# A change to a kernel

A Trainium2 kernel in raw Bass. Each change is traced through the code before it is run; then its result is given, and at the end why.

## The inputs

From the reference program:

~~~python
D_MODEL = 1024
BATCH = 1
SEQ = 512
DEPTH = 1
CHUNK = 64
N_LEFT_CHUNKS = 8
BAND = (N_LEFT_CHUNKS + 1) * CHUNK
HEAD_DIM = 64
N_HEADS_A = 8
N_HEADS_B = 8
WIDTH_A = N_HEADS_A * HEAD_DIM
WIDTH_B = N_HEADS_B * HEAD_DIM
POOL_WINDOWS = (2, 4, 8, 16)
N_POOL_GROUPS = len(POOL_WINDOWS)
POOL_GROUP_DIM = D_MODEL // 8
WIDTH_C = N_POOL_GROUPS * POOL_GROUP_DIM
N_BRANCHES = 3
MAX_REL_DIST = 2 * CHUNK
REL_TABLE = MAX_REL_DIST + CHUNK
D_FF = 2816
CONV_WIDTH = 3
Q_BLOCK = 128
EPS = 1e-6
IN_SIZES = (WIDTH_A, WIDTH_A, WIDTH_A, WIDTH_B, WIDTH_B, WIDTH_B, WIDTH_C,
            N_BRANCHES * D_MODEL)
IN_COLS = sum(IN_SIZES)
IN_SPLITS = [int(v) for v in np.cumsum(IN_SIZES)[:-1]]
kernel_name = "hybrid_chunk_causal_gated_branches"
_drawn_inputs = setup_inputs
def setup_inputs(seed: int = 0) -> dict:
    key = jax.random.key(seed)
    ks = jax.random.split(key, 20)
    f32 = jnp.float32
    n = lambda k, shape, s: jax.random.normal(k, shape, f32) * s
    L = DEPTH
    return {
        "x": n(ks[0], (BATCH, SEQ, D_MODEL), 1.0),
        "norm_mix": 1.0 + n(ks[1], (L, D_MODEL), 0.05),
        "w_in": n(ks[2], (L, D_MODEL, IN_COLS), D_MODEL ** -0.5),
        "b_gate": n(ks[3], (L, N_BRANCHES * D_MODEL), 0.1),
        "q_norm_a": 1.0 + n(ks[4], (L, HEAD_DIM), 0.05),
        "k_norm_a": 1.0 + n(ks[5], (L, HEAD_DIM), 0.05),
        "rel_bias_a": n(ks[6], (L, N_HEADS_A, REL_TABLE), 0.5),
        "w_pool": n(ks[7], (L, N_POOL_GROUPS, POOL_GROUP_DIM, POOL_GROUP_DIM), POOL_GROUP_DIM ** -0.5),
        "pool_scale": 1.0 + n(ks[8], (L, WIDTH_C), 0.1),
        "w_branch_a": n(ks[9], (L, WIDTH_A, D_MODEL), WIDTH_A ** -0.5),
        "w_branch_b": n(ks[10], (L, WIDTH_B, D_MODEL), WIDTH_B ** -0.5),
        "w_branch_c": n(ks[11], (L, WIDTH_C, D_MODEL), WIDTH_C ** -0.5),
        "w_out": n(ks[12], (L, D_MODEL, D_MODEL), D_MODEL ** -0.5),
        "norm_ffn": 1.0 + n(ks[13], (L, D_MODEL), 0.05),
        "w_up": n(ks[14], (L, D_MODEL, 2 * D_FF), D_MODEL ** -0.5),
        "conv_w": n(ks[15], (L, CONV_WIDTH, 2 * D_FF), CONV_WIDTH ** -0.5),
        "conv_b": n(ks[16], (L, 2 * D_FF), 0.02),
        "w_down": n(ks[17], (L, D_FF, D_MODEL), D_FF ** -0.5),
    }
def setup_inputs(seed=0):
    import zlib
    import numpy as np
    out = dict(_drawn_inputs(seed))
    spreads = {}
    factors = {'q_norm_a': 8.0, 'k_norm_a': 8.0, 'conv_b': 4.229}
    for name, (base, spread) in spreads.items():
        noise = np.random.default_rng([zlib.crc32(name.encode()), seed]).standard_normal(out[name].shape)
        drawn = base * np.exp(spread * noise) if base else spread * noise
        out[name] = __import__('jax').numpy.asarray(drawn.astype(out[name].dtype))
    for name, factor in factors.items():
        out[name] = (out[name] * factor).astype(out[name].dtype)
    return out
~~~

## The kernel

This version passes the check below. Parts that the changes do not touch are left out, as marked.

~~~python
import concourse.bass as bass
from concourse import mybir
from contextlib import ExitStack
FP32 = mybir.dt.float32
F32R = mybir.dt.float32r
ACT = mybir.ActivationFunctionType
ALU = mybir.AluOpType
P = 128
S = 512
TT = S // P
D = 1024
KD = D // P
HD = 64
# ... lines 14 to 19 left out
REL = 192
REL_ROW = 640
MASKED = -1e30
WINDOWS = (2, 4, 8, 16)
UNIT = KD * P
Q_A, K_A, V_A, Q_B, K_B, V_B, U_C, GATE = 0, 4, 8, 12, 16, 20, 24, 28
N_QK0 = 0
N_VA = 2
N_VB = 6
N_SLOT = 10
N_MERGE = N_SLOT + 4 * 8 + 2
N_OUT = N_MERGE + 3 * KD
N_UP = N_OUT + KD
N_DOWN = N_UP + 2 * KF
N_END = N_DOWN + KF
S_OFF = (896, 1024, 512, 0)
T_OFF = (0, 512, 1024, 896)
SCORES = 1280
# ... lines 38 to 44 stand in the diff
          w_branch_a, w_branch_b, w_branch_c, w_out, norm_ffn, w_up, conv_w, conv_b, w_down, out):
    ctx = ExitStack()
    with ctx:
        def sb(name, shape, dt=FP32):
            return ctx.enter_context(nc.sbuf_tensor(name, shape, dt))
        def sem(name):
            return ctx.enter_context(nc.semaphore(name))
# ... lines 52 to 56 left out
        w_raw = sb("w_raw", [P, 2, UNIT])
        w_hi = sb("w_hi", [P, 2, UNIT], F32R)
        w_lo = sb("w_lo", [P, 2, UNIT], F32R)
# ... lines 60 to 64 left out
        g_row = sb("g_row", [KD, P])
        g_mix = sb("g_mix", [P, KD])
        rows = sb("rows", [P, 2, P])
# ... lines 68 to 70 left out
        hstat = sb("hstat", [P, 2, 3, TT])
# ... lines 72 to 76 left out
        CW0, CW1, BG, GM, GF = (0, 0), (0, 44), (0, 88), (0, 112), (0, 120)
        CW2, CB, PSC, GQ, GK = (1, 0), (1, 44), (1, 88), (1, 92), (1, 93)
# ... lines 79 to 83 left out
        frow, = region(32, ("frow", [8, 2, REL_ROW], FP32))
        o_hi, o_lo, gates = region(0, ("o_hi", [P, 2 * KB, S], F32R), ("o_lo", [P, 2 * KB, S], F32R),
                                   ("gates", [P, 2 * KD, S], FP32))
        (v_a, v_b, bias_rev, pa1, qk_hi, qk_lo, pt_hi, pt_lo, vp_hi, vp_lo, pa0, qk_raw, sq, rn, nt) = region(
            64, ("v_a", [P, TT, WB], FP32), ("v_b", [P, TT, WB], FP32), ("bias_rev", [P, 2, S], FP32),
            ("pa1", [P, 3 * P * 8], FP32),
            ("qk_hi", [P, 2, S], F32R), ("qk_lo", [P, 2, S], F32R),
            ("pt_hi", [P, SCORES], F32R), ("pt_lo", [P, SCORES], F32R),
            ("vp_hi", [P, TT, P], F32R), ("vp_lo", [P, TT, P], F32R),
# ... lines 93 to 104 left out
        m_hi, m_lo, oc_hi, oc_lo, x_re, mg = region(
# ... lines 106 to 116 left out
        ps = ctx.enter_context(nc.psum_tensor("ps", [P, 8, S], FP32))
        frow_dram = nc.dram_tensor("rel_bias_rows", (8, REL_ROW), FP32, kind="Internal").ap()
        x_landed = [sem(f"x_landed{t}") for t in range(TT)]
        gmix_landed, gmix_in_psum, gmix_ready = sem("gmix_landed"), sem("gmix_in_psum"), sem("gmix_ready")
        rows_landed, rel_landed, bias_landed, frow_stored = (sem("rows_landed"), sem("rel_landed"),
                                                             sem("bias_landed"), sem("frow_stored"))
        wp_landed = sem("wp_landed")
        xre_landed = [sem("xre_landed0"), sem("xre_landed1")]
        w_landed = [sem("w_landed0"), sem("w_landed1")]
        hi_ready, lo_ready, unit_done = sem("hi_ready"), sem("lo_ready"), sem("unit_done")
        const_step, const_ready, rows_zero = sem("const_step"), sem("const_ready"), sem("rows_zero")
        par_in_psum, par_ready = sem("par_in_psum"), sem("par_ready")
        ssq_done, ln_done, exp0_done, tok_step, rstd_ready = (sem("ssq_done"), sem("ln_done"), sem("exp0_done"),
# ... lines 130 to 136 stand in the diff
        heads_step = sem("heads_step")
        refined, gain_ready = sem("refined"), sem("gain_ready")
        hat_ready, qk_hi_ready, qk_lo_ready = sem("hat_ready"), sem("qk_hi_ready"), sem("qk_lo_ready")
        s_done, negmax_ready, exp_done, recip_done, p_ready = (
            sem("s_done"), sem("negmax_ready"), sem("exp_done"), sem("recip_done"), sem("p_ready"))
# ... lines 142 to 145 left out
        pv_done, o_hi_ready, o_lo_ready = sem("pv_done"), sem("o_hi_ready"), sem("o_lo_ready")
        gate_stored = sem("gate_stored")
        u_init, u_stored, win_step, pl_step, pl_ready = (sem("u_init"), sem("u_stored"), sem("win_step"),
# ... lines 149 to 151 left out
        pl_hi_ready, pl_lo_ready, wp_hi_ready, wp_lo_ready = (sem("pl_hi_ready"), sem("pl_lo_ready"),
                                                              sem("wp_hi_ready"), sem("wp_lo_ready"))
# ... lines 154 to 158 left out
        x1_ready, x1_sq, x1_ss, h2_hi, h2_lo = (sem("x1_ready"), sem("x1_sq"), sem("x1_ss"), sem("h2_hi"), sem("h2_lo"))
# ... lines 160 to 166 left out
        block = ctx.enter_context(nc.Block())
# ... lines 168 to 174 stand in the diff
        win_v = w_in[0].rearrange("(k p) (j c) -> p k j c", p=P, c=P)
# ... lines 176 to 182 left out
        @block.sync
# ... lines 184 to 189 stand in the diff
                for i, src in enumerate(halves):
                    k, c = src.shape[1], src.shape[-1]
                    dst = w_raw[:, slot, i * k * c:(i + 1) * k * c].rearrange("p (k c) -> p k c", k=k)
                    sp.dma_start(dst, src).then_inc(w_landed[slot], 16)
            def cols(n, slot, view, j):
                load(n, slot, [view[:, 0:4, j, :], view[:, 4:8, j, :]])
            def values(n0, c0):
                for u in range(4):
# ... lines 198 to 203 stand in the diff
                b = N_SLOT + 4 * s
# ... lines 205 to 209 left out
            with sp.Fori(1, 3) as s:
                slot(s, s + (Q_A + 1), s + (K_A + 1))
            slot(3, Q_B, K_B)
            with sp.Fori(4, 7) as s:
# ... lines 214 to 217 left out
            sp.wait_ge(negmax_ready, 8 * TT)
# ... lines 219 to 224 stand in the diff
                    n = mm * 6 + (N_MERGE + 3 * i)
# ... lines 226 to 232 stand in the diff
            sp.dma_start(x_re[:, :, :], xw[:, 2:4, :]).then_inc(xre_landed[1], 16)
            with sp.Fori(1, KD // 2) as mm:
                for i in range(2):
                    cols(mm * 2 + (N_OUT + i), i, wo_v, mm * 2 + i)
            with sp.Fori(0, KF) as j:
                cols(j * 2 + N_UP, 0, wu_v, j)
                cols(j * 2 + (N_UP + 1), 1, wu_v, j + KF)
            with sp.Fori(0, KF // 2) as kk:
                for i in range(2):
                    load(kk * 2 + (N_DOWN + i), i, [wd_v[:, bass.ds(kk * 2 + i, 1), h, :] for h in range(2)])
            for b8 in range(8):
                sp.wait_ge(out_ready, b8 + 1)
                sp.dma_start(out_v[:, b8 // 2, b8 % 2, :], out_sb[:, b8, :]).then_inc(out_stored, 16)
            sp.wait_ge(out_stored, 8 * 16)
        @block.gpsimd
        def _(pool):
            pool.memset(rows[:, :, :], 0.0).then_inc(rows_zero, 1)
# ... lines 250 to 259 left out
            pool.affine_select(out=causal_b[:, :], in_=causal_b[:, :], compare_op=ALU.is_gt, fill=MASKED, base=0,
# ... lines 261 to 266 stand in the diff
            windows = bass.AP(frow_dram.tensor, 0, [[REL_ROW, 8], [1, P], [1, S]])
            def bias_load(hh, h):
                if not (isinstance(hh, int) and hh < 2):
                    pool.wait_ge(negmax_ready, hh * 4 - 4)
                pool.dma_start(bias_rev[:, h, :], windows[hh, :, :]).then_inc(bias_landed, 16)
                pool.wait_ge(bias_landed, hh * 16 + 16)
                pool.tensor_tensor(bias_rev[0:HD, h, 0:HD], masked[0:HD, 0, :], masked[0:HD, 1, :], ALU.add)\
                    .then_inc(bias_ready, 1)
            bias_load(0, 0)
            bias_load(1, 1)
# ... lines 277 to 281 left out
            newton(0, 0)
# ... lines 283 to 290 stand in the diff
                pool.wait_ge(u_stored, g + 1)
                src, width, n = u_pad[:, g, :], 1, 0
                if g >= 1:
                    pool.wait_ge(pl_ready, g)
                while width < w:
                    lo = 2 * width - 1
                    dst = win[:, n % 2, :]
                    ins = pool.tensor_tensor(dst[:, lo:16 + S], src[:, lo:16 + S],
                                             src[:, lo - width:16 + S - width], ALU.add)
                    src, width, n = dst, 2 * width, n + 1
# ... lines 301 to 313 left out
            with pool.Fori(2, KD // 2) as mm:
                for i in range(2):
                    pool.wait_ge(x1_ss, mm * 2 + (i - 1))
# ... lines 317 to 326 left out
        @block.scalar
# ... lines 328 to 343 stand in the diff
                    a.wait_ge(unit_done, n - 1)
                act(w_hi[:, slot, :], w_raw[:, slot, :], ACT.Copy).then_inc(hi_ready, 1)
            def hi_at(n, slot, half):
                a.wait_ge(w_landed[slot], half * 32 + 32)
                a.wait_ge(unit_done, n - 1)
                act(w_hi[:, slot, :], w_raw[:, slot, :], ACT.Copy).then_inc(hi_ready, 1)
            a.preload_act_table_set("natural_log_exp_and_others")
            a.wait_ge(const_ready, 1)
            for t in range(TT):
# ... lines 353 to 355 left out
                act(tok[:, 2, t:t + 1], tok[:, 0, t:t + 1], ACT.Ln, scale=1.0 / D, bias=eps[:, :]).then_inc(ln_done, 1)
# ... lines 357 to 367 stand in the diff
                a.wait_ge(unit_done, used)
                if prev:
                    a.wait_ge(qk_lo_ready, t - 1)
                act(qk_raw[:, i, :], ps[:, bank, :], ACT.Copy).then_inc(proj_raw, 1)
                act(sq[:, i, :], ps[:, bank, :], ACT.Square).then_inc(proj_sq, 1)
            def norm_a(t, i, bank):
                a.wait_ge(ss_done, t + 1)
                act(sq[:, i, :], ps[:, bank, :], ACT.Identity, scale=1.0 / HD, bias=eps[:, :]).then_inc(ms_done, 1)
# ... lines 376 to 379 left out
            def hat_hi(t, i):
                a.wait_ge(hat_ready, t + 1)
                act(qk_hi[:, i, :], qk_raw[:, i, :], ACT.Copy).then_inc(qk_hi_ready, 1)
# ... lines 383 to 389 left out
            after(N_VA + 1)
            hat_hi(0, 0)
            hat_hi(1, 1)
            after(N_VA + 2)
            after(N_VA + 3)
            act(v_a[:, :, :], ps[:, V_A_BANKS[0]:V_A_BANKS[0] + 4, :], ACT.Copy).then_inc(v_stored, 1)
# ... lines 396 to 405 stand in the diff
                    for i, (qt, c, n) in enumerate(segs()):
                        a.wait_ge(negmax_ready, hh * 4 + (i + 1))
                        act(pa[h][:, c:c + n], pa[h][:, c:c + n], ACT.Exp, scale=-1.0, bias=hstat[:, h, 0, qt:qt + 1],
                            accum_out=hstat[:, h, 1, qt:qt + 1]).then_inc(exp_done, 1)
                else:
                    a.wait_ge(s_done, s + 1)
                    a.wait_ge(t_done, hh - 1)
# ... lines 413 to 415 left out
            def vp_split_hi(s, v, pair, first):
# ... lines 417 to 419 left out
                act(vp_hi[:, :, :], v[:, :, cols], ACT.Copy).then_inc(vp_hi_ready, 1)
            def pt_split_hi(s, h, first):
                a.wait_ge(t_done, s * 2 + h + 1)
                if not first:
                    a.wait_ge(pv_done, s * 2 + h)
                flat = ps[:, HEAD[h]:HEAD[h] + 3, :].rearrange("p b c -> p (b c)")[:, 0:SCORES]
                act(pt_hi[:, :], flat, ACT.Copy).then_inc(pt_hi_ready, 1)
            def o_split_hi(s, h):
# ... lines 428 to 430 left out
                act(dst, ps[rowsl, HEAD[h], :], ACT.Copy).then_inc(o_hi_ready, 1)
            def gate_store(g, bank, used):
                a.wait_ge(unit_done, used)
                dst = gates[:, g, :]
                act(dst, ps[:, bank, :], ACT.Identity, bias=pcol(BG, g)).then_inc(gate_stored, 1)
            def slot(s, attn, proj):
                b = s * 4 + N_SLOT
                half = s * 2 + N_SLOT // 2
                first = isinstance(s, int) and s == 0
                if attn == "A":
                    vp_split_hi(s, v_a, s, first)
                    attn_probs(s, 0, attn)
                    attn_probs(s, 1, attn)
                else:
                    attn_probs(s, 0, attn)
# ... lines 446 to 458 stand in the diff
                elif proj == "B":
                    a.wait_ge(unit_done, b + 2)
                    act(qk_hi[:, 1, :], ps[:, PROJ[1], :], ACT.Copy).then_inc(qk_hi_ready, 1)
                hi_at(b + 3, 1, half + 1)
                o_split_hi(s, 0)
                pt_split_hi(s, 1, False)
                if proj == "A":
# ... lines 466 to 484 left out
            attn_probs(s, 0, "B")
            attn_probs(s, 1, "B")
            vp_split_hi(s, v_b, 3, False)
            def u_store(i, bank):
                a.wait_ge(unit_done, b + i + 1)
                if i == 0:
# ... lines 491 to 498 stand in the diff
            act(wp_hi[:, :, :], wp_raw[:, :, :], ACT.Copy).then_inc(wp_hi_ready, 1)
            o_split_hi(s, 0)
            pt_split_hi(s, 1, False)
            hi_at(b + 4, 0, half + 2)
            u_store(2, PROJ[0])
            o_split_hi(s, 1)
            hi_at(b + 5, 1, half + 2)
            u_store(3, PROJ[1])
            def pl_hi_split(g):
# ... lines 508 to 510 left out
                act(pl_hi[:, g % 2, :], pl[:, :], ACT.Copy).then_inc(pl_hi_ready, 1)
            def oc_split_hi(g):
                a.wait_ge(mix_done, g + 1)
                act(oc_hi[:, g, :], ps[:, MIX + g, :], ACT.Copy, scale=pcol(PSC, g)).then_inc(oc_hi_ready, 1)
            pl_hi_split(0)
            pl_hi_split(1)
            hi(b + 6, 0)
# ... lines 518 to 523 stand in the diff
            def merge(mm, i, first):
                m = mm * 2 + i
                n = mm * 6 + (N_MERGE + 3 * i)
                h3 = mm * 3
                for br in range(2):
                    g = gates[:, m + KD * br, :]
                    last = act(g, g, ACT.Sigmoid)
                last.then_inc(sig_ab, 1)
                hi_at(n + 2, i, h3 + ((N_MERGE + 3 * i + 2) // 2))
                hi_at(n + 3, 1 - i, h3 + ((N_MERGE + 3 * i + 3) // 2))
# ... lines 534 to 541 stand in the diff
            merge(0, 0, True)
            merge(0, 1, False)
            with a.Fori(1, KD // 2) as mm:
                merge(mm, 0, False)
                merge(mm, 1, False)
            a.preload_act_table_set("natural_log_exp_and_others")
            def xt_store(half_no):
                a.wait_ge(xre_t_done, half_no + 1)
                for i in range(4):
                    src = ps[:, 4 + i, :].rearrange("p (k t) -> p k t", k=2)
                    act(x_t[:, 2 * i:2 * i + 2, half_no * 256:half_no * 256 + 256], src, ACT.Copy)\
                        .then_inc(xt_stored, 1)
            def out_tile(m, i, h2):
                a.wait_ge(x1_ready, m + 1)
                x1m = x1_t[:, m, :]
                if not (isinstance(m, int) and m < 2):
                    a.wait_ge(x1_ss, m - 1)
                act(sq_x1[:, i, :], x1m, ACT.Square).then_inc(x1_sq, 1)
                hm = h_hi[:, m, :]
                act(hm, x1m, ACT.Copy, scale=pcol(GF, m)).then_inc(h2_hi, 1)
# ... lines 562 to 578 left out
            def x1_store(half_no):
                a.wait_ge(x1n_t_done, half_no + 1)
                for t in range(TT):
                    last = act(x1[:, t, half_no * S:half_no * S + S], ps[:, 4 + t, :], ACT.Copy)
# ... lines 583 to 616 left out
        def _(d):
            v = nc.vector
            def lo(n, slot):
                d.wait_ge(hi_ready, n + 1)
                v.tensor_tensor(w_lo[:, slot, :], w_raw[:, slot, :], r32(w_hi[:, slot, :]), ALU.subtract)\
                    .then_inc(lo_ready, 1)
# ... lines 623 to 625 left out
            v.memset(ones_heads[HD:P, HD:P], 1.0).then_inc(heads_step, 1)
# ... lines 627 to 639 left out
            lo(N_QK0, 0)
            d.wait_ge(gmix_ready, 1)
            for k in range(KD):
# ... lines 643 to 649 stand in the diff
            v.tensor_copy(frow[:, 0, 0:64], frow[:, 0, 64:65].to_broadcast([8, 64])).then_inc(frow_ready, 1)
            v.tensor_copy(frow[:, 0, 64 + REL:], frow[:, 0, 63 + REL:64 + REL].to_broadcast([8, REL_ROW - 64 - REL]))\
# ... lines 652 to 659 left out
                                       in1=nt[:, i, :], op0=ALU.mult, op1=ALU.mult).then_inc(hat_ready, 1)
            def hat_lo(t, i):
# ... lines 662 to 667 stand in the diff
            d.wait_ge(par_ready, 1)
            v.tensor_scalar(qk_gain[:, :], par[:, GQ[0], GQ[1]:GQ[1] + 2], -0.5, None, ALU.mult).then_inc(gain_ready, 1)
            d.wait_ge(gain_ready, 1)
            lo(N_VA + 1, 1)
            lo(N_VA + 2, 0)
            hat(0, 0)
            hat(1, 1)
            lo(N_VA + 3, 1)
            hat_lo(0, 0)
# ... lines 677 to 684 stand in the diff
            def softmax_logits(s, h):
                for qt, c, n in segs():
                    v.tensor_tensor_reduce(out=pa[h][:, c:c + n], in0=scores_of(h, c, n), in1=bias_rev[:, h, n - 1::-1],
                                           scale=-0.125, scalar=-MASKED, op0=ALU.add, op1=ALU.min,
# ... lines 689 to 698 stand in the diff
                hh = s * 2 + h
                d.wait_ge(keep_done, hh - 7)
                d.wait_ge(p_ready, hh)
                for qt, c, n in segs():
                    e = seg2(qt)
                    last = v.tensor_tensor_scan(rev(suffix, e, n), rev(keep[h], c, n), rev(keep[h], c, n), 1.0,
                                                ALU.mult, ALU.bypass)
                last.then_inc(scan_done, 1)
                d.wait_ge(scan_done, hh - 7)
                d.wait_ge(beta_done, hh - 7)
                for qt, c, n in segs():
                    e = seg2(qt)
                    last = v.tensor_tensor(pa[h][:, c:c + n], pa[h][:, c:c + n], suffix[:, e + 1:e + 1 + n], ALU.mult)
                last.then_inc(p_ready, 1)
# ... lines 713 to 719 left out
            def pt_split_lo(s, h):
                d.wait_ge(pt_hi_ready, s * 2 + h + 1)
                v.tensor_tensor(pt_lo[:, :], scores_of(h, 0, SCORES), r32(pt_hi[:, :]), ALU.subtract).then_inc(pt_lo_ready, 1)
            def o_split_lo(s, h):
# ... lines 724 to 726 left out
                v.tensor_tensor(o_lo[rw, at, :], ps[rw, HEAD[h], :], r32(o_hi[rw, at, :]), ALU.subtract)\
                    .then_inc(o_lo_ready, 1)
# ... lines 729 to 732 left out
            def slot(s, attn, proj):
                b = s * 4 + N_SLOT
                first = isinstance(s, int) and s == 0
                t = s * 2 + 2
                if attn == "A":
                    d.wait_ge(s_done, s + 1)
                    d.wait_ge(bias_ready, s * 2 + 2)
                    if not first:
# ... lines 741 to 744 left out
                    softmax_logits(s, 1)
# ... lines 746 to 759 stand in the diff
                o_split_lo(s, 0)
                pt_split_lo(s, 1)
                if proj == "A":
                    hat(t, 0)
                lo(b + 4, 0)
                if proj == "A":
# ... lines 766 to 775 left out
            for qt in range(TT):
                c = seg2(qt) + P * (qt + 1)
                last = v.memset(suffix[:, c:c + 1], 1.0)
            last.then_inc(suffix_init, 1)
            d.wait_ge(suffix_init, 1)
            with d.Fori(4, 7) as s:
                slot(s, "B", "B")
            s, b = 7, N_SLOT + 28
# ... lines 784 to 792 stand in the diff
            v.tensor_tensor_scan(inv[:, 1, :], inv[:, 0, :], inv[:, 0, :], 0.0, ALU.add, ALU.bypass).then_inc(inv_step, 1)
            d.wait_ge(inv_step, 2)
            v.reciprocal(inv[:, 2, :], inv[:, 1, :]).then_inc(inv_step, 1)
            d.wait_ge(wp_hi_ready, 1)
            v.tensor_tensor(wp_lo[:, :, :], wp_raw[:, :, :], r32(wp_hi[:, :, :]), ALU.subtract).then_inc(wp_lo_ready, 1)
            o_split_lo(s, 0)
            pt_split_lo(s, 1)
            lo(b + 4, 0)
# ... lines 801 to 804 left out
            def pooled(g):
# ... lines 806 to 810 left out
                v.scalar_tensor_tensor(out=pl[:, :], in0=sums[:, 16:], scalar=1.0 / w, in1=u_pad[:, g, 16:],
                                       op0=ALU.mult, op1=ALU.subtract).then_inc(pl_step, 1)
# ... lines 813 to 818 left out
                v.tensor_tensor(pl_lo[:, g % 2, :], pl[:, :], r32(pl_hi[:, g % 2, :]), ALU.subtract)\
                    .then_inc(pl_lo_ready, 1)
            def oc_split_lo(g):
                d.wait_ge(oc_hi_ready, g + 1)
                v.scalar_tensor_tensor(out=oc_lo[:, g, :], in0=ps[:, MIX + g, :], scalar=pcol(PSC, g),
                                       in1=r32(oc_hi[:, g, :]), op0=ALU.mult, op1=ALU.subtract).then_inc(oc_lo_ready, 1)
            pooled(0)
# ... lines 826 to 831 stand in the diff
                m = mm * 2 + i
                n = mm * 6 + (N_MERGE + 3 * i)
                bank = 4 * i
                gm = [gates[:, m + KD * br, :] for br in range(2)]
                lo(n + 2, i)
                if not first:
                    d.wait_ge(m_lo_ready, m)
                d.wait_ge(sig_ab, m + 1)
                d.wait_ge(unit_done, n + 1)
                v.tensor_tensor(mg[:, 0, :], ps[:, bank, :], gm[0], ALU.mult)
                v.tensor_tensor(mg[:, 1, :], ps[:, bank + 1, :], gm[1], ALU.mult).then_inc(mg_step, 1)
                d.wait_ge(mg_step, m * 3 + 1)
# ... lines 844 to 851 stand in the diff
                d.wait_ge(mg_step, m * 3 + 3)
                v.tensor_tensor(mg[:, 0, :], mg[:, 0, :], mg[:, 2, :], ALU.add).then_inc(mg_ready, 1)
                lo(n + 4, i)
                d.wait_ge(m_hi_ready, m + 1)
                at = m
                v.tensor_tensor(m_lo[:, at, :], mg[:, 0, :], r32(m_hi[:, at, :]), ALU.subtract).then_inc(m_lo_ready, 1)
            merge(0, 0, True)
            merge(0, 1, False)
            with d.Fori(1, KD // 2) as mm:
                merge(mm, 0, False)
                merge(mm, 1, False)
            def out_tile(m, bank):
                d.wait_ge(unit_done, m + (N_OUT + 1))
                at = m
                v.tensor_tensor(x1_t[:, at, :], ps[:, bank, :], x_t[:, at, :], ALU.add).then_inc(x1_ready, 1)
            def h2_split_lo(m):
                d.wait_ge(h2_hi, m + 1)
# ... lines 869 to 885 stand in the diff
            d.wait_ge(ffn_step, 1)
# ... lines 887 to 913 left out
            def a_split(k, slot):
                d.wait_ge(a_hi_ready, k + 1)
                src = act_sb[:, k, :]
# ... lines 917 to 932 left out
        def _(pe):
# ... lines 934 to 938 left out
            def tile_of(n, slot, bank, channels_ready=None, midway=None):
                pe.wait_ge(lo_ready, n + 1)
                for k in range(KD):
                    c = slice(k * P, k * P + P)
                    if channels_ready is not None:
                        pe.wait_ge(channels_ready, k + 1)
                    if midway is not None and k == KD // 2:
                        midway()
                    last = product(ps[:, bank, :], w_hi[:, slot, c], w_lo[:, slot, c], h_hi[:, k, :], h_lo[:, k, :],
                                   k == 0, k == KD - 1)
                last.then_inc(unit_done, 1)
            pe.wait_ge(const_ready, 1)
            pe.wait_ge(gmix_landed, 16)
            nc.tensor.transpose(ps[:, 0, 0:KD], g_row[:, :], ident[0:KD, 0:KD]).then_inc(gmix_in_psum, 1)
            pe.wait_ge(gmix_ready, 1)
            for t in range(TT):
# ... lines 955 to 961 stand in the diff
            for t in range(2):
                last = nc.tensor.transpose(ps[:, PAR_BANK, t * P:t * P + P], rows[:, t, :], ident[:, :])
            last.then_inc(par_in_psum, 1)
            def values(n0, banks, u):
                pe.wait_ge(lo_ready, n0 + u + 1)
                for kk in range(2):
                    k = 2 * u + kk
                    for t in range(TT):
                        c = slice(kk * WB, kk * WB + WB)
# ... lines 971 to 976 stand in the diff
                mm3(ps[:, bank, :], ones_heads[:, :], sq[:, i, :], start=True, stop=True).then_inc(ss_done, 1)
            values(N_VA, V_A_BANKS, 0)
# ... lines 979 to 981 left out
            for u in range(1, 4):
                values(N_VA, V_A_BANKS, u)
# ... lines 984 to 986 left out
            def scores(s, attn):
                for qt, c, n in segs():
                    q = slice(qt * P, qt * P + P)
                    dst = [ps[:, HEAD[h]:HEAD[h] + 3, :].rearrange("p b c -> p (b c)")[:, c:c + n] for h in range(2)]
                    for i, (a_q, a_k) in enumerate(((qk_hi, qk_lo), (qk_lo, qk_hi), (qk_hi, qk_hi))):
                        for h in range(2):
                            r = slice(HD * h, HD * h + HD)
                            last = mm3(dst[h], a_q[r, 0, q], a_k[r, 1, 0:n], start=i == 0, stop=i == 2 and attn == "A")
                    if attn == "B":
                        for h in range(2):
                            last = mm3(dst[h][:, qt * P:n], ident_b[:, :], causal_b[:, :], start=False, stop=True)
                last.then_inc(s_done, 1)
            def transposes(s, h):
                pe.wait_ge(p_ready, s * 2 + h + 1)
                flat = ps[:, HEAD[h]:HEAD[h] + 3, :].rearrange("p b c -> p (b c)")
                for kt in range(TT):
                    for qt in range(kt, TT):
                        c = T_OFF[kt] + P * (qt - kt)
                        last = nc.tensor.transpose(flat[:, c:c + P],
                                                   pa[h][:, S_OFF[qt] + kt * P:S_OFF[qt] + kt * P + P], ident[:, :])
                last.then_inc(t_done, 1)
            def output(s, h):
# ... lines 1009 to 1011 left out
                for kt in range(TT):
                    n = S - P * kt
                    c = slice(T_OFF[kt], T_OFF[kt] + n)
                    last = product(ps[:, HEAD[h], P * kt:S], vp_hi[:, kt, :], vp_lo[:, kt, :], pt_hi[:, c], pt_lo[:, c],
                                   kt == 0, kt == TT - 1)
                last.then_inc(pv_done, 1)
            def slot(s, attn, proj):
                b = s * 4 + N_SLOT
# ... lines 1020 to 1030 stand in the diff
                tile_of(b + 1, 1, PROJ[1])
                output(s, 0)
                if proj == "A":
                    sumsq(t, 0, HEAD[0] + 1)
                transposes(s, 1)
                if proj == "A":
                    sumsq(t + 1, 1, HEAD[0] + 2)
                elif proj == "B":
                    pe.wait_ge(qk_lo_ready, s * 2 + 3)
                else:
                    pe.wait_ge(u_stored, 1)
# ... lines 1042 to 1045 left out
                elif proj == "U":
                    pe.wait_ge(u_stored, 2)
                tile_of(b + 3, 1, PROJ[1])
            slot(0, "A", "A")
            with pe.Fori(1, 3) as s:
                slot(s, "A", "A")
            slot(3, "A", "B")
            with pe.Fori(4, 7) as s:
# ... lines 1054 to 1066 stand in the diff
                bank = 4 * i
                sl = (i, 1 - i, i)
                pe.wait_ge(lo_ready, n + 1)
                if not first:
# ... lines 1071 to 1073 left out
                for br in range(2):
                    for k in range(KB):
                        c = slice((KB * br + k) * P, (KB * br + k) * P + P)
                        last = product(ps[:, bank + br, :], w_hi[:, sl[0], c], w_lo[:, sl[0], c],
# ... lines 1078 to 1091 stand in the diff
                    c = slice(k * P, k * P + P)
                    last = product(ps[:, bank + 3, :], w_hi[:, sl[2], c], w_lo[:, sl[2], c], oc_hi[:, k, :],
                                   oc_lo[:, k, :], k == 0, k == KB - 1)
                last.then_inc(unit_done, 1)
            merge(0, 0, True)
            merge(0, 1, True)
            with pe.Fori(1, KD // 2) as mm:
                merge(mm, 0, False)
                merge(mm, 1, False)
            def x_half(half_no):
                pe.wait_ge(xre_landed[half_no], 16)
# ... lines 1103 to 1106 left out
                for k in range(KD):
                    for t in range(2):
                        c = (k % 2) * 256 + t * P
                        last = nc.tensor.transpose(ps[:, 4 + k // 2, c:c + P], x_re[:, t, k * P:k * P + P], ident[:, :])
                last.then_inc(xre_t_done, 1)
            def out_tile(n, slot, bank):
                pe.wait_ge(lo_ready, n + 1)
                for k in range(KD):
                    c = slice(k * P, k * P + P)
                    last = product(ps[:, bank, :], w_hi[:, slot, c], w_lo[:, slot, c], m_hi[:, k, :], m_lo[:, k, :],
                                   k == 0, k == KD - 1)
                last.then_inc(unit_done, 1)
# ... lines 1119 to 1123 left out
            with pe.Fori(1, KD // 2) as mm:
                for i in range(2):
                    pe.wait_ge(x1_ready, mm * 2 + (i - 1))
                    out_tile(mm * 2 + (N_OUT + i), i, i)
            def x1_back(half_no):
                for k in range(4):
                    for t in range(TT):
                        last = nc.tensor.transpose(ps[:, 4 + t, k * P:k * P + P],
                                                   x1_t[:, 4 * half_no + k, t * P:t * P + P], ident[:, :])
                last.then_inc(x1n_t_done, 1)
            def x1_sum_channels():
# ... lines 1135 to 1141 stand in the diff
                        e = 2 * i + gv
                        if not first:
                            pe.wait_ge(cin_ready, jj * 4 + (e - 3))
# ... lines 1145 to 1150 stand in the diff
            pe.wait_ge(x1n_stored, 1)
            x1_back(1)
# ... lines 1153 to 1155 left out
            def down(k, slot, start):
                pe.wait_ge(lo_ready, k + (N_DOWN + 1))
                pe.wait_ge(a_lo_ready, k + 1)
                for b8 in ((4, 5, 6, 7, 0, 1, 2, 3) if start else range(8)):
# ... lines 1160 to 1163 left out
                    last = product(ps[:, b8, :], a_hi[:, slot, tk], a_lo[:, slot, tk], w_hi[:, slot, c],
                                   w_lo[:, slot, c], start, False)
                last.then_inc(unit_done, 1)
# ... lines 1167 to 1196 left out
~~~

## The check

Each version is built for the chip and then run in the instruction-level simulator with its race detector on. The run must end, and the outputs must be finite and agree with the reference within bounds. A version can fail by a data race, a semaphore race, a deadlock, NaN or inf, wrong values, a read of memory that it has not written, or a refusal by the build. The simulator fills memory that was never written with NaN and refuses most reads of bytes that still belong to an earlier tile.

## Change 1, to the kernel above

~~~diff
--- before.py
+++ after.py
@@ -38,7 +38,7 @@
 PROJ = (0, 1)
 HEAD = (5, 2)
 V_A_BANKS = (2, 3, 4, 5)
-V_B_BANKS = (0, 1, 6, 7)
+V_B_BANKS = (6, 7, 0, 1)
 PAR_BANK = 6
 MIX = 4
 def build(nc, x, norm_mix, w_in, b_gate, q_norm_a, k_norm_a, rel_bias_a, w_pool, pool_scale,
@@ -130,7 +130,8 @@
                                                               sem("tok_step"), sem("rstd_ready"))
         xs_ready, xs_used, h_hi_ready, h_lo_ready = sem("xs_ready"), sem("xs_used"), sem("h_hi_ready"), sem("h_lo_ready")
         frow_step, frow_ready, bias_ready = sem("frow_step"), sem("frow_ready"), sem("bias_ready")
-        v_stored = sem("v_stored")
+        v_b_half = sem("v_b_half")
+        v_stored, v_b_stored = sem("v_stored"), sem("v_b_stored")
         proj_raw, proj_sq = sem("proj_raw"), sem("proj_sq")
         ss_done, ms_done, lnq_done, expq_done, newton_step, rn_ready = (
             sem("ss_done"), sem("ms_done"), sem("lnq_done"), sem("expq_done"), sem("newton_step"), sem("rn_ready"))
@@ -168,7 +169,7 @@
         def r32(ap):
             return ap.bitcast(FP32)
         def segs():
-            return [(qt, S_OFF[qt], P * (qt + 1)) for qt in (3, 2, 0, 1)]
+            return [(qt, S_OFF[qt], P * (qt + 1)) for qt in (3, 2, 1, 0)]
         def seg2(qt):
             return S_OFF[qt] + (0, 1, 2, 3)[(3, 2, 0, 1).index(qt)]
         xw = x[0].rearrange("(t p) d -> p t d", p=P)
@@ -184,6 +185,8 @@
         def _(sp):
             for t in range(TT):
                 sp.dma_start(x_in[:, t, :], xw[:, t, :]).then_inc(x_landed[t], 16)
+                if t == 0:
+                    sp.dma_start(g_row[:, :], norm_mix[0].rearrange("(k c) -> k c", c=P)).then_inc(gmix_landed, 16)
             def load(n, slot, halves):
                 if not (isinstance(n, int) and n < 2):
                     sp.wait_ge(lo_ready, n - 1)
@@ -198,6 +201,15 @@
                     load(n0 + u, u % 2, [win_c[:, 2 * u + i:2 * u + i + 1, c0:c0 + WB] for i in range(2)])
             cols(N_QK0, 0, win_v, Q_A)
             cols(N_QK0 + 1, 1, win_v, K_A)
+            sp.wait_ge(rows_zero, 1)
+            for src, (t, c), n in ((conv_w[0, 0], CW0, 44), (conv_w[0, 1], CW1, 44), (b_gate[0], BG, 24),
+                                   (norm_ffn[0], GF, 8), (conv_w[0, 2], CW2, 44),
+                                   (conv_b[0], CB, 44), (pool_scale[0], PSC, 4)):
+                sp.dma_start(rows[c:c + n, t, :], src.rearrange("(r c) -> r c", c=P)).then_inc(rows_landed, 16)
+            for src, (t, c) in ((q_norm_a, GQ), (k_norm_a, GK)):
+                for i in range(2):
+                    sp.dma_start(rows[c:c + 1, t, i * HD:(i + 1) * HD], src[:, :]).then_inc(rows_landed, 16)
+            sp.dma_start(frow[:, 1, 0:REL], rel_bias_a[0]).then_inc(rel_landed, 16)
             values(N_VA, V_A * P)
             values(N_VB, V_B * P)
             def slot(s, qj, kj):
@@ -219,6 +231,8 @@
             sp.dma_start(wp_raw[:, :, :], w_pool[0].rearrange("g c e -> c g e")).then_inc(wp_landed, 16)
             for i in range(2):
                 cols(b + 4 + i, i, win_v, GATE + 14 + i)
+            sp.wait_ge(p_ready, 16)
+            sp.dma_start(x_re[:, :, :], xw[:, 0:2, :]).then_inc(xre_landed[0], 16)
             with sp.Fori(0, KD // 2) as mm:
                 for i in range(2):
                     m = mm * 2 + i
@@ -226,7 +240,6 @@
                     load(n, i, [wa_v[:, :, m, :], wb_v[:, :, m, :]])
                     cols(n + 1, 1 - i, win_v, m + (GATE + 2 * KD))
                     load(n + 2, i, [wc_v[:, 0:2, m, :], wc_v[:, 2:4, m, :]])
-            sp.dma_start(x_re[:, :, :], xw[:, 0:2, :]).then_inc(xre_landed[0], 16)
             cols(N_OUT, 0, wo_v, 0)
             cols(N_OUT + 1, 1, wo_v, 1)
             sp.wait_ge(xre_t_done, 1)
@@ -261,6 +274,9 @@
                                pattern=[[-1, P]], channel_multiplier=1)
             pool.affine_select(out=ident[:, :], in_=ident[:, :], compare_op=ALU.not_equal, fill=1.0, base=0,
                                pattern=[[-1, P]], channel_multiplier=1).then_inc(const_ready, 1)
+            pool.wait_ge(hi_ready, N_QK0 + 2)
+            pool.wait_ge(lo_ready, N_QK0 + 1)
+            pool.tensor_tensor(w_lo[:, 1, :], w_raw[:, 1, :], r32(w_hi[:, 1, :]), ALU.subtract).then_inc(lo_ready, 1)
             pool.wait_ge(frow_ready, 3)
             pool.dma_start(frow_dram[:, :], frow[:, 0, :]).then_inc(frow_stored, 16)
             pool.wait_ge(frow_stored, 16)
@@ -283,8 +299,8 @@
             newton(1, 1)
             with pool.Fori(0, 3) as s:
                 bias_load(s * 2 + 2, 0)
+                bias_load(s * 2 + 3, 1)
                 newton(s * 2 + 2, 0)
-                bias_load(s * 2 + 3, 1)
                 newton(s * 2 + 3, 1)
             step = 0
             for g, w in enumerate(WINDOWS):
@@ -328,16 +344,6 @@
         def _(act_e):
             a = act_e
             act = nc.scalar.activation
-            a.dma_start(g_row[:, :], norm_mix[0].rearrange("(k c) -> k c", c=P)).then_inc(gmix_landed, 16)
-            a.wait_ge(rows_zero, 1)
-            for src, (t, c), n in ((conv_w[0, 0], CW0, 44), (conv_w[0, 1], CW1, 44), (b_gate[0], BG, 24),
-                                   (norm_ffn[0], GF, 8), (conv_w[0, 2], CW2, 44),
-                                   (conv_b[0], CB, 44), (pool_scale[0], PSC, 4)):
-                a.dma_start(rows[c:c + n, t, :], src.rearrange("(r c) -> r c", c=P)).then_inc(rows_landed, 16)
-            for src, (t, c) in ((q_norm_a, GQ), (k_norm_a, GK)):
-                for i in range(2):
-                    a.dma_start(rows[c:c + 1, t, i * HD:(i + 1) * HD], src[:, :]).then_inc(rows_landed, 16)
-            a.dma_start(frow[:, 1, 0:REL], rel_bias_a[0]).then_inc(rel_landed, 16)
             def hi(n, slot):
                 a.wait_ge(w_landed[slot], ((n // 2 + 1) * 32) if isinstance(n, int) else 0)
                 if not (isinstance(n, int) and n < 2):
@@ -357,11 +363,11 @@
                 a.wait_ge(ln_done, t + 1)
                 act(tok[:, 3, t:t + 1], tok[:, 2, t:t + 1], ACT.Exp, scale=-0.5).then_inc(exp0_done, 1)
             hi(0, 0)
+            hi(1, 1)
             a.wait_ge(gmix_ready, 1)
-            a.wait_ge(xs_used, TT)
             for k in range(KD):
+                a.wait_ge(xs_used, k + 1)
                 act(h_hi[:, k, :], ps[:, k, :], ACT.Copy, scale=g_mix[:, k:k + 1]).then_inc(h_hi_ready, 1)
-            hi(1, 1)
             def after(n):
                 hi(n + 2, n % 2)
             def proj_a(t, i, bank, used, prev):
@@ -396,10 +402,10 @@
             for u in range(3):
                 after(N_VB + u)
             a.wait_ge(unit_done, N_VB + 4)
-            act(v_b[:, 0:2, :], ps[:, V_B_BANKS[0]:V_B_BANKS[0] + 2, :], ACT.Copy).then_inc(v_stored, 1)
+            act(v_b[:, 2:4, :], ps[:, V_B_BANKS[2]:V_B_BANKS[2] + 2, :], ACT.Copy).then_inc(v_stored, 1)
             after(N_VB + 3)
             a.wait_ge(par_ready, 1)
-            a.wait_ge(v_stored, 3)
+            a.wait_ge(v_stored, 2)
             def attn_probs(s, h, branch):
                 hh = s * 2 + h
                 if branch == "A":
@@ -446,13 +452,16 @@
                     attn_probs(s, 1, attn)
                     vp_split_hi(s, v_b, s - 4, False)
                 t = s * 2 + 2
+                if attn == "A":
+                    pt_split_hi(s, 0, first)
                 if proj == "A":
                     proj_a(t, 0, PROJ[0], b + 1, True)
                 elif proj == "B":
                     a.wait_ge(unit_done, b + 1)
                     act(qk_hi[:, 0, :], ps[:, PROJ[0], :], ACT.Copy).then_inc(qk_hi_ready, 1)
+                if attn == "B":
+                    pt_split_hi(s, 0, first)
                 hi_at(b + 2, 0, half + 1)
-                pt_split_hi(s, 0, first)
                 if proj == "A":
                     proj_a(t + 1, 1, PROJ[1], b + 2, True)
                     norm_a(t, 0, HEAD[0] + 1)
@@ -491,8 +500,8 @@
                     a.wait_ge(u_init, 1)
                 act(u_pad[:, i, 16:16 + S], ps[:, bank, :], ACT.Copy).then_inc(u_stored, 1)
             u_store(0, PROJ[0])
+            pt_split_hi(s, 0, False)
             hi_at(b + 2, 0, half + 1)
-            pt_split_hi(s, 0, False)
             u_store(1, PROJ[1])
             hi_at(b + 3, 1, half + 1)
             a.wait_ge(wp_landed, 16)
@@ -518,6 +527,8 @@
             gate_store(14, PROJ[0], b + 5)
             hi(b + 7, 1)
             gate_store(15, PROJ[1], b + 6)
+            oc_split_hi(0)
+            oc_split_hi(1)
             pl_hi_split(2)
             pl_hi_split(3)
             a.wait_ge(gate_stored, 2 * KD)
@@ -534,8 +545,8 @@
                 a.wait_ge(unit_done, n + 2)
                 act(mg[:, 3, :], ps[:, 4 * i + 2, :], ACT.Sigmoid, bias=pcol(BG, m + 2 * KD)).then_inc(sig_c, 1)
                 if first:
-                    for g in range(4):
-                        oc_split_hi(g)
+                    oc_split_hi(2)
+                    oc_split_hi(3)
                 hi_at(n + 4, i, h3 + ((N_MERGE + 3 * i + 4) // 2))
                 a.wait_ge(mg_ready, m + 1)
                 act(m_hi[:, m, :], mg[:, 0, :], ACT.Copy).then_inc(m_hi_ready, 1)
@@ -643,7 +654,6 @@
                 d.wait_ge(h_hi_ready, k + 1)
                 v.scalar_tensor_tensor(out=h_lo[:, k, :], in0=ps[:, k, :], scalar=g_mix[:, k:k + 1],
                                        in1=r32(h_hi[:, k, :]), op0=ALU.mult, op1=ALU.subtract).then_inc(h_lo_ready, 1)
-            lo(N_QK0 + 1, 1)
             d.wait_ge(rel_landed, 16)
             v.tensor_scalar(frow[:, 0, 64:64 + REL], frow[:, 1, 0:REL], 8.0, None, ALU.mult).then_inc(frow_ready, 1)
             d.wait_ge(frow_ready, 1)
@@ -662,6 +672,7 @@
                 d.wait_ge(qk_hi_ready, t + 1)
                 v.tensor_tensor(qk_lo[:, i, :], qk_raw[:, i, :], r32(qk_hi[:, i, :]), ALU.subtract)\
                     .then_inc(qk_lo_ready, 1)
+            d.wait_ge(lo_ready, N_VA)
             lo(N_VA, 0)
             d.wait_ge(par_in_psum, 1)
             v.tensor_copy(par[:, :, :], ps[:, PAR_BANK, 0:2 * P].rearrange("p (t c) -> p t c", t=2)).then_inc(par_ready, 1)
@@ -677,8 +688,8 @@
             hat_lo(1, 1)
             for u in range(5):
                 lo(N_VB + u, u % 2)
-            d.wait_ge(unit_done, N_VB + 4)
-            v.tensor_copy(v_b[:, 2:4, :], ps[:, V_B_BANKS[2]:V_B_BANKS[2] + 2, :]).then_inc(v_stored, 1)
+            d.wait_ge(v_b_half, 1)
+            v.tensor_copy(v_b[:, 0:2, :], ps[:, V_B_BANKS[0]:V_B_BANKS[0] + 2, :]).then_inc(v_b_stored, 1)
             lo(N_VB + 5, 1)
             def scores_of(h, c, n):
                 return ps[:, HEAD[h]:HEAD[h] + 3, :].rearrange("p b c -> p (b c)")[:, c:c + n]
@@ -689,10 +700,10 @@
                                            accum_out=hstat[:, h, 0, qt:qt + 1]).then_inc(negmax_ready, 1)
             def softmax_scale(s, h):
                 hh = s * 2 + h
-                d.wait_ge(exp_done, hh * 4 + 4)
-                v.reciprocal(hstat[:, h, 2, :], hstat[:, h, 1, :]).then_inc(recip_done, 1)
-                d.wait_ge(recip_done, hh + 1)
-                for qt, c, n in segs():
+                for i, (qt, c, n) in enumerate(segs()):
+                    d.wait_ge(exp_done, hh * 4 + (i + 1))
+                    v.reciprocal(hstat[:, h, 2, qt:qt + 1], hstat[:, h, 1, qt:qt + 1]).then_inc(recip_done, 1)
+                    d.wait_ge(recip_done, hh * 4 + (i + 1))
                     last = v.tensor_scalar(pa[h][:, c:c + n], pa[h][:, c:c + n], hstat[:, h, 2, qt:qt + 1], None, ALU.mult)
                 last.then_inc(p_ready, 1)
             def sticks(s, h):
@@ -746,14 +757,13 @@
                 else:
                     sticks(s, 0)
                     vp_split_lo(s, v_b, s - 4)
+                    sticks(s, 1)
+                pt_split_lo(s, 0)
                 if proj == "B":
                     raw_lo(t, 0)
                 lo(b + 2, 0)
-                pt_split_lo(s, 0)
                 if attn == "A":
                     softmax_scale(s, 1)
-                else:
-                    sticks(s, 1)
                 if proj == "B":
                     raw_lo(t + 1, 1)
                 lo(b + 3, 1)
@@ -784,9 +794,9 @@
             sticks(s, 0)
             vp_split_lo(s, v_b, 3)
             v.memset(u_pad[:, :, 0:16], 0.0).then_inc(u_init, 1)
+            sticks(s, 1)
+            pt_split_lo(s, 0)
             lo(b + 2, 0)
-            pt_split_lo(s, 0)
-            sticks(s, 1)
             lo(b + 3, 1)
             v.memset(inv[:, 0, :], 1.0).then_inc(inv_step, 1)
             d.wait_ge(inv_step, 1)
@@ -826,6 +836,8 @@
             pooled(1)
             lo(b + 6, 0)
             lo(b + 7, 1)
+            oc_split_lo(0)
+            oc_split_lo(1)
             pooled(2)
             pooled(3)
             def merge(mm, i, first):
@@ -844,8 +856,8 @@
                 v.tensor_tensor(mg[:, 0, :], mg[:, 0, :], mg[:, 1, :], ALU.add).then_inc(mg_step, 1)
                 lo(n + 3, 1 - i)
                 if first:
-                    for g in range(4):
-                        oc_split_lo(g)
+                    oc_split_lo(2)
+                    oc_split_lo(3)
                 d.wait_ge(sig_c, m + 1)
                 d.wait_ge(unit_done, n + 3)
                 v.tensor_tensor(mg[:, 2, :], ps[:, bank + 3, :], mg[:, 3, :], ALU.mult).then_inc(mg_step, 1)
@@ -869,17 +881,17 @@
                 at = m
                 v.scalar_tensor_tensor(out=h_lo[:, at, :], in0=x1_t[:, at, :], scalar=pcol(GF, m),
                                        in1=r32(h_hi[:, at, :]), op0=ALU.mult, op1=ALU.subtract).then_inc(h2_lo, 1)
-            lo(N_OUT + 2, 0)
             d.wait_ge(xt_stored, 8)
             out_tile(0, 0)
+            lo(N_OUT + 2, 0)
+            out_tile(1, 1)
             lo(N_OUT + 3, 1)
-            out_tile(1, 1)
             h2_split_lo(0)
             h2_split_lo(1)
             with d.Fori(1, KD // 2) as mm:
                 for i in range(2):
+                    out_tile(mm * 2 + i, i)
                     lo(mm * 2 + (N_OUT + i + 2), i)
-                    out_tile(mm * 2 + i, i)
                     h2_split_lo(mm * 2 + i)
             d.wait_ge(x1_exp, 1)
             v.tensor_tensor(ffn_t[:, 1, :], r_ffn[:, :], r_ffn[:, :], ALU.mult).then_inc(ffn_step, 1)
@@ -955,7 +967,8 @@
                 pe.wait_ge(xs_ready, t + 1)
                 for k in range(KD):
                     last = nc.tensor.transpose(ps[:, k, t * P:t * P + P], x_scaled[:, t, k * P:k * P + P], ident[:, :])
-                last.then_inc(xs_used, 1)
+                    if t == TT - 1:
+                        last.then_inc(xs_used, 1)
             tile_of(N_QK0, 0, PROJ[0], channels_ready=h_lo_ready)
             tile_of(N_QK0 + 1, 1, PROJ[1])
             pe.wait_ge(rows_landed, 11 * 16)
@@ -971,6 +984,8 @@
                         tk = slice(t * P, t * P + P)
                         last = product(ps[:, banks[t], :], h_hi[:, k, tk], h_lo[:, k, tk], w_hi[:, u % 2, c],
                                        w_lo[:, u % 2, c], k == 0, k == KD - 1)
+                        if n0 == N_VB and k == KD - 1 and t == 1:
+                            last.then_inc(v_b_half, 1)
                 last.then_inc(unit_done, 1)
             def sumsq(t, i, bank):
                 pe.wait_ge(proj_sq, t + 1)
@@ -1020,11 +1035,14 @@
                 t = s * 2 + 2
                 pe.wait_ge(qk_lo_ready, s * 2 + 2)
                 if isinstance(s, int) and s == 0:
-                    pe.wait_ge(v_stored, 3)
+                    pe.wait_ge(v_stored, 1)
+                    pe.wait_ge(v_b_stored, 1)
                 else:
                     pe.wait_ge(o_lo_ready, s * 2)
                 scores(s, attn)
-                if not (isinstance(s, int) and s == 0):
+                if isinstance(s, int) and s == 0:
+                    pe.wait_ge(v_stored, 2)
+                else:
                     pe.wait_ge(gate_stored, s * 2)
                 tile_of(b, 0, PROJ[0])
                 transposes(s, 0)
@@ -1054,13 +1072,18 @@
                 slot(s, "B", "B")
             slot(7, "B", "U")
             b = N_SLOT + 28
-            for i in range(2):
-                pe.wait_ge(u_stored, 3 + i)
-                tile_of(b + 4 + i, i, PROJ[i])
             def mix(g):
                 pe.wait_ge(pl_lo_ready, g + 1)
                 product(ps[:, MIX + g, :], wp_hi[:, g, :], wp_lo[:, g, :], pl_hi[:, g % 2, :], pl_lo[:, g % 2, :],
                         True, True).then_inc(mix_done, 1)
+            pe.wait_ge(u_stored, 3)
+            tile_of(b + 4, 0, PROJ[0])
+            pe.wait_ge(wp_lo_ready, 1)
+            pe.wait_ge(o_lo_ready, 16)
+            mix(0)
+            mix(1)
+            pe.wait_ge(u_stored, 4)
+            tile_of(b + 5, 1, PROJ[1])
             def merge(mm, i, first):
                 m = mm * 2 + i
                 n = mm * 6 + (N_MERGE + 3 * i)
@@ -1078,14 +1101,10 @@
                                        o_hi[:, KB * br + k, :], o_lo[:, KB * br + k, :], k == 0, k == KB - 1)
                 last.then_inc(unit_done, 1)
                 if first and i == 0:
-                    pe.wait_ge(wp_lo_ready, 1)
-                    pe.wait_ge(o_lo_ready, 16)
-                    mix(0)
-                    mix(1)
+                    mix(2)
+                    mix(3)
                 tile_of(n + 1, sl[1], bank + 2)
                 if first and i == 0:
-                    mix(2)
-                    mix(3)
                     pe.wait_ge(oc_lo_ready, 4)
                 pe.wait_ge(lo_ready, n + 3)
                 for k in range(KB):
@@ -1135,7 +1154,6 @@
                 pe.wait_ge(x1_ss, KD - 1)
                 mm3(ps[:, 2, :], ones_all[:, :], ss_x1[:, :], start=True, stop=True).then_inc(x1_total, 1)
             x1_back(0)
-            pe.wait_ge(x1_ready, KD)
             def up(jj, first):
                 for i in range(2):
                     for gv in range(2):
@@ -1145,6 +1163,8 @@
                         elif e == 2:
                             pe.wait_ge(x1_ms, 1)
                         begins = first and e == 0
+                        if first and e < 2:
+                            pe.wait_ge(x1_ready, KD - 1 + e)
                         tile_of(jj * 4 + (N_UP + e), gv, e, channels_ready=h2_lo if begins else None,
                                 midway=x1_sum_channels if begins else None)
             up(0, True)
~~~

### Trace

1. Inventory in diff order.
 - `V_B_BANKS` becomes (6,7,0,1); `v_b_half` and `v_b_stored` are new; `segs()` runs 3,2,1,0.
 - SP takes over the `g_row`, `rows` and `frow` loads. `x_re` half 0 loads before the merges, after `p_ready` 16.
 - Pool computes `w_lo` slot 1 for unit 1; the second `bias_load` precedes `newton`.
 - ACT: `hi(1,1)` earlier, per-channel `xs_used`, v_b half swap, `pt_split_hi` and `oc_split_hi` moved.
 - DVE: unit 1's `lo` removed, v_b half swap, per-segment reciprocal, `sticks(s,1)`, `pt_split_lo`, `oc_split_lo` and `out_tile` moved.
 - PE: `xs_used` per k, `v_b_half`, split v waits, mixes earlier, `x1_ready` KD-1+e.

2. Segments. Offsets: qt3 at 0..511, qt2 at 512..895, qt0 at 896..1023, qt1 at 1024..1279. Does qt0's start in bank 1 damage qt2, which shares that bank? Qt2's three passes and causal addition finish before qt1 and qt0. The Trainium skill's page on PSUM says a start clears bits, not data, so qt2's finished sums survive. `seg2` keeps the literal (3,2,0,1), so the suffix offsets and their extra columns do not move. ACT and DVE both enumerate `segs()`, so counter i names the same qt.

3. Parameter loads. Rows: 7+4=11 DMAs against `rows_landed, 11 * 16`. SP waits `rows_zero`, which Pool supplies unconditionally at its start. Units 0 and 1 are loaded before that wait. `rel_landed` and `gmix_landed` still have one increment of 16 each, and their readers wait.

4. Pool's unit 1. Can the counter `lo_ready` be met by the wrong increment? Pool waits `lo_ready` 1 (DVE unit 0) and `hi_ready` 2, then raises to 2. DVE waits `lo_ready` N_VA=2 before `lo(N_VA, 0)` raises to 3. Increments are fully ordered. SP's load of unit 2 needs 1, unit 3 needs 2: the right slots. Slot 1's next `w_hi` write waits on `unit_done` 2. Pool touches SBUF only, with fp32 views and an F32R output as DVE used. ACT reaches `hi(1,1)` without needing Pool beyond `const_ready`, so no cycle.

5. Channels. `xs_used` rises 8 times, at t=3. k=0 waits 1, k=4 waits 5, k=7 waits 8. PE completes in order, so banks k are complete for all t. ACT reads bank k while PE writes k+1: separate banks. Bank 0 is rewritten only behind `h_lo_ready` 1. The placement of `x_scaled` relative to `h_hi` is in left-out lines.

6. v_b. At u=3, kk=1, t=1 the last product finishes token tiles 0 and 1 in banks 6 and 7; `v_b_half` becomes 1. DVE copies 6:8 to `v_b[:,0:2]` while PE writes banks 0 and 1. ACT takes banks 0:2 to `v_b[:,2:4]` after `unit_done` N_VB+4. Does the first write of bank 6 meet the parameter copy or early statistics? `values` waits `lo_ready` 7, and DVE does `par` and both `hat` before that `lo`. Scores in banks 2..7 wait `v_stored` 1 and `v_b_stored` 1; `tile_of(b)` in bank 0 waits `v_stored` 2. ACT reads DVE's half only from slot 4, behind PE's wait, `s_done` and later chains.

7. Bias. `bias_load(2s+3,1)` waits `negmax_ready` 8s+8, i.e. both heads of slot s. Does slot s's second head need newton(2s+2)? It needs `bias_ready` 2s+2, already raised; `hat` comes after the logits. For s=0,1,2 no cycle.

8. Softmax scaling. `recip_done` waits are 4hh+1..4hh+4, matching four increments per head. Head 0 waits 1..4; head 7 waits 29..32. Each reciprocal reads its own column after that exp's increment. `p_ready` still rises once per head.

9. pt moves. In A slots, `pt_split_hi(s,0)` waits for `t_done` 2s+1; PE issues `tile_of(b)` and transposes without needing `proj_a`. DVE has finished `softmax_scale(s,0)` by then. In B slots, DVE runs `sticks(s,1)` before `pt_split_lo(s,0)`; ACT runs both `attn_probs` first, the second needing `t_done` 2s from the previous slot. The single `suffix` is protected by `p_ready` hh. Slot 7: `u_init` precedes `sticks(7,1)`, so `u_store(0)` frees. No circular wait.

10. Mixes. PE runs tile b+4, then waits `wp_lo_ready`, `o_lo_ready` 16 and `pl_lo_ready` 1 and 2. ACT reaches `pl_hi_split(0)` and `(1)` before `hi(b+6)`, and `u_store(3)` needs only unit b+3's completion. Banks 4,5 are free after all head outputs were split. ACT's `hi(b+7)` waits for tile b+5, after mix(1), which needs nothing later. Mixes 2,3 use banks 6,7; `oc_lo_ready` 4 guards the third merge product and the next use of banks 4..7. Earlier `oc` writes for g=0,1 now coexist with pooling 2,3; overlap is decided by left-out region lines.

11. `x_re`. Is `p_ready` 16 enough? It ends DVE's stick reads of keep and suffix, but PE's last transposes and output(7,1) remain. If `x_re` shared bytes with pt, vp or pa, that would race; the start of its region and other overlays are left out, so this stays unproven. SP's wait is reachable without merge weights.

12. Output tiles. DVE `out_tile(0)` and `(1)` need units N_OUT and N_OUT+1, split during the merges. In the loop, tile 2 needs `lo(N_OUT+2)` done earlier; tile 7 likewise. In `up`, e=0 waits 7 (bank 0's last reader, tile 6), e=1 waits 8 (bank 1, tile 7). `x1_back(1)` follows those waits. Bank 2 keeps `x1_ms`.

13. Weighing. Every printed count, bank handover and wait chain closes. The riskiest new access is the early `x_re` load, guarded by `sp.wait_ge(p_ready, 16)`, with its aliasing unseen. The forecast is a pass, with a data race there as the main alternative.

Verdict before the run: it passes the check (chance of passing: 71 in 100).

### Result

The version passed the check.

## Why change 1 passed

A near version failed with a semaphore race:

~~~text
SemaphoreRace: DVE (I-1826) increments semaphore 117:lo_ready from 2 to 3 and is not ordered after SP (I-78)'s wait for it >= 2, which can be met by Pool (I-523) (incremented it to 2) and also by this update: on hardware the wait may pass after either.
~~~

From that version to this one:

~~~diff
--- before.py
+++ after.py
@@ -673,4 +673,5 @@
                 v.tensor_tensor(qk_lo[:, i, :], qk_raw[:, i, :], r32(qk_hi[:, i, :]), ALU.subtract)\
                     .then_inc(qk_lo_ready, 1)
+            d.wait_ge(lo_ready, N_VA)
             lo(N_VA, 0)
             d.wait_ge(par_in_psum, 1)
~~~

The weakest place is the shared counter `lo_ready` once unit 1's low half moves to Pool. Its waiters read a value as "all earlier units are split". SP's load of unit 3 waits `lo_ready` >= 2 before it overwrites `w_raw` slot 1, and PE's `tile_of(N_QK0 + 1, 1, PROJ[1])` waits for the same 2 before it reads `w_lo` slot 1.

Pool orders itself after unit 0 with `pool.wait_ge(lo_ready, N_QK0 + 1)`. The other direction is supplied by `d.wait_ge(lo_ready, N_VA)`, with N_VA = 2, before `lo(N_VA, 0)`. The near version lacks only that line. There `lo` for unit 2 waits only for `hi_ready` 3, and ACT's `hi` for unit 2 waits for `unit_done` 1, so nothing on that path needs Pool's subtraction.

The message names this case: DVE's increment is not ordered after SP's wait for >= 2, which either Pool's or DVE's increment can meet. If DVE's came first, SP could overwrite `w_raw` slot 1 under Pool's read and PE could read an unfinished `w_lo`; not run on a chip. In the kernel before the change, DVE made both increments in program order.

The deciding rule is the message's: no increment may be able to meet a wait that did not count it, unless it is ordered after that wait or after the increments that the wait counted. The code shows which line supplies the order.

The trace in hindsight. The forecast was right. Step 4 decided it: it asked whether the wrong increment could meet `lo_ready`, and closed that with Pool's wait for 1 and DVE's wait for N_VA = 2 ahead of the increment to 3. Its numbers recount: unit 2's load needs 1, unit 3's needs 2. Steps 5, 10 and 11 left buffer overlays to left-out lines. The pass settles those doubts for the simulator: the `x_scaled` and `h_hi` placement, the `oc` writes beside pooling, and the early `x_re` load after `p_ready` 16 raised no race.

To carry over. When one increment of a running counter moves to another engine, check the order on both sides: the moved increment must be ordered after the one before it or after the waits which that one meets, and the old engine's next increment after the moved one or after the waits which the moved one meets, or a waiter can be released by the wrong unit.
